# A change to a kernel

A Trainium2 kernel in Tile. Each change is traced through the code before it is run; then its result is given, and at the end why.

## The inputs

From the reference program:

~~~python
D_MODEL = 1024
BATCH = 1
SEQ = 512
DEPTH = 1
HEAD_DIM = 64
D_MIX = D_MODEL
SWA_WIDTH = D_MIX // 2
MOBA_WIDTH = D_MIX - SWA_WIDTH
SWA_Q_HEADS = SWA_WIDTH // HEAD_DIM
SWA_KV_HEADS = 2
SWA_KV_WIDTH = SWA_KV_HEADS * HEAD_DIM
MOBA_HEADS = MOBA_WIDTH // HEAD_DIM
N_HEADS_TOTAL = SWA_Q_HEADS + MOBA_HEADS
WINDOW = 128
SWA_BLOCK = 128
MOBA_BLOCK = 256
MOBA_TOPK = 3
MOBA_QCHUNK = 32
NUM_BUCKETS = 32
MAX_DISTANCE = 1024
PLE_DIM = 256
RMS_EPS = 1e-6
IN_SPLITS = (SWA_WIDTH, SWA_KV_WIDTH, SWA_KV_WIDTH, SWA_WIDTH,
             MOBA_WIDTH, MOBA_WIDTH, MOBA_WIDTH, MOBA_WIDTH)
IN_COLS = sum(IN_SPLITS)
kernel_name = "hybrid_swa_sink_moba_t5bias_ple"
_drawn_inputs = setup_inputs
def setup_inputs(seed: int = 0) -> dict:
    key = jax.random.key(seed)
    ks = jax.random.split(key, 12)
    f32 = jnp.float32
    return {
        "x": jax.random.normal(ks[0], (BATCH, SEQ, D_MODEL), f32),
        "p": jax.random.normal(ks[1], (DEPTH, BATCH, SEQ, PLE_DIM), f32),
        "norm_in": 1.0 + 0.02 * jax.random.normal(ks[2], (DEPTH, D_MODEL), f32),
        "w_in": jax.random.normal(ks[3], (DEPTH, D_MODEL, IN_COLS), f32) * D_MODEL ** -0.5,
        "sinks": 0.5 * jax.random.normal(ks[4], (DEPTH, SWA_Q_HEADS), f32),
        "rel_bias": 0.5 * jax.random.normal(ks[5], (NUM_BUCKETS, N_HEADS_TOTAL), f32),
        "w_out": jax.random.normal(ks[6], (DEPTH, D_MIX, D_MODEL), f32) * D_MIX ** -0.5,
        "ple_norm": 1.0 + 0.02 * jax.random.normal(ks[7], (DEPTH, D_MODEL), f32),
        "w_ple_gate": jax.random.normal(ks[8], (DEPTH, D_MODEL, D_MODEL), f32) * D_MODEL ** -0.5,
        "w_ple_proj": jax.random.normal(ks[9], (DEPTH, PLE_DIM, D_MODEL), f32) * (0.5 * PLE_DIM ** -0.5),
        "final_norm": 1.0 + 0.02 * jax.random.normal(ks[10], (D_MODEL,), f32),
    }
def setup_inputs(seed=0):
    import zlib
    import numpy as np
    out = dict(_drawn_inputs(seed))
    spreads = {}
    factors = {'norm_in': 8.0,
     'sinks': 54.619,
     'ple_norm': 64.0,
     'final_norm': 8.539,
     'p': 7.411,
     'w_ple_gate': 8.0,
     'w_ple_proj': 7.444}
    for name, (base, spread) in spreads.items():
        noise = np.random.default_rng([zlib.crc32(name.encode()), seed]).standard_normal(out[name].shape)
        drawn = base * np.exp(spread * noise) if base else spread * noise
        out[name] = __import__('jax').numpy.asarray(drawn.astype(out[name].dtype))
    for name, factor in factors.items():
        out[name] = (out[name] * factor).astype(out[name].dtype)
    return out
~~~

## The kernel

This version passes the check below.

~~~python
import math
from collections import deque
from contextlib import ExitStack
import concourse.bass as bass
import concourse.tile as tile
from concourse import mybir
from concourse.masks import make_identity
from concourse._compat import with_exitstack
F32 = mybir.dt.float32
BF16 = mybir.dt.bfloat16
F32R = mybir.dt.float32r
AF = mybir.ActivationFunctionType
ALU = mybir.AluOpType
P = 128
SEQ = 512
D = 1024
NT = SEQ // P
KC = D // P
DH = 64
HA = 8
HB = 8
NBUCK = 32
PLE = 256
EPS = 1e-6
RD = D ** -0.5
SCALE = DH ** -0.5
NEG = -1.0e30
JB = 640
JA = 384
JT = JB + JA
MANUAL = {mybir.EngineType.PE, mybir.EngineType.SP}
C_AQ, C_AK, C_AG, C_BQ, C_BK, C_BV, C_BG = 0, 512, 768, 1280, 1792, 2304, 2816
@with_exitstack
def hybrid_layer_kernel(
    ctx: ExitStack,
    tc: tile.TileContext,
    x: bass.AP,
    p: bass.AP,
    norm_in: bass.AP,
    w_in: bass.AP,
    sinks: bass.AP,
    rel_bias: bass.AP,
    w_out: bass.AP,
    ple_norm: bass.AP,
    w_ple_gate: bass.AP,
    w_ple_proj: bass.AP,
    final_norm: bass.AP,
    onehot: bass.AP,
    out: bass.AP,
):
    nc = tc.nc
    x2d = x.rearrange("b (t p) d -> (b t) p d", p=P)
    p2d = p.rearrange("l b (t p) d -> (l b t) p d", p=P)
    o2d = out.rearrange("b (t p) d -> (b t) p d", p=P)
    wi = w_in.rearrange("l (k p) c -> p (l k) c", p=P)
    wo = w_out.rearrange("l (k p) c -> p (l k) c", p=P)
    wg = w_ple_gate.rearrange("l (k p) c -> p (l k) c", p=P)
    wp = w_ple_proj.rearrange("l (k p) c -> p (l k) c", p=P)
    def bcast(ap, n):
        return bass.AP(tensor=ap.tensor, offset=ap.offset, ap=[[0, P], [1, n]])
    PS = bass.MemoryType.PSUM
    cpool = ctx.enter_context(tc.tile_pool(name="cpool", bufs=1))
    wraw = ctx.enter_context(tc.tile_pool(name="wraw", bufs=2))
    whl = ctx.enter_context(tc.tile_pool(name="whl", bufs=2))
    hpool = ctx.enter_context(tc.tile_pool(name="hpool", bufs=1))
    small = ctx.enter_context(tc.tile_pool(name="small", bufs=5))
    dram = ctx.enter_context(tc.tile_pool(name="dram", bufs=1, space=bass.MemoryType.DRAM))
    psum = ctx.enter_context(tc.tile_pool(name="psum", bufs=2, space=PS))
    ctx.enter_context(tc.manual_schedule(engines=MANUAL))
    def bank(shape, name, tag):
        return psum.tile(shape, F32, name=name, tag=tag)
    def tok(t):
        return slice(t * P, (t + 1) * P)
    class Weights:
        def __init__(self, name, srcs, a=KC, pool=None, cuts=4, engines="AD"):
            self.name, self.srcs, self.a, self.cuts, self.engines = name, srcs, a, cuts, engines
            self.pool = pool or whl
            self.done, self.raw, self.flat = 0, None, None
        def load(self):
            if self.raw is not None:
                return
            self.raw = wraw.tile([P, 2048], F32, name="raw_" + self.name, tag="raw")
            v = self.raw.rearrange("p (a b) -> p a b", a=self.a)
            o = 0
            for s in self.srcs:
                nc.sync.dma_start(v[:, :, o:o + s.shape[2]], s)
                o += s.shape[2]
        def split(self):
            self.load()
            if self.flat is None:
                hi = self.pool.tile([P, 2048], F32R, name="hi_" + self.name, tag="whi")
                lo = self.pool.tile([P, 2048], F32R, name="lo_" + self.name, tag="wlo")
                self.flat = hi, lo
                self.hi = hi.rearrange("p (a b) -> p a b", a=self.a)
                self.lo = lo.rearrange("p (a b) -> p a b", a=self.a)
            if self.done == self.cuts:
                return
            hi, lo = self.flat
            w = 2048 // self.cuts
            sl = slice(self.done * w, (self.done + 1) * w)
            nc.scalar.activation(hi[:, sl], self.raw[:, sl], AF.Copy)
            e = nc.gpsimd if self.engines[1] == "P" and self.done % 2 else nc.vector
            e.tensor_sub(lo[:, sl], self.raw[:, sl], hi[:, sl].bitcast(F32))
            self.done += 1
        def finish(self):
            while self.done < self.cuts:
                self.split()
    def add_part(r, part):
        s = small.tile([P, 1], F32, name="rs")
        nc.gpsimd.tensor_add(s, epst if r is None else r, part)
        return s
    def rstd(r):
        s = small.tile([P, 1], F32, name="rs3")
        nc.gpsimd.tensor_tensor(s, r, mhalf, op=ALU.pow)
        return s
    def three(acc, sh, sl, mh, ml, first, last):
        nc.tensor.matmul(acc, sh, mh, start=first, stop=False)
        nc.tensor.matmul(acc, sh, ml, start=False, stop=False)
        nc.tensor.matmul(acc, sl, mh, start=False, stop=last)
    def split_T(hi, lo, src):
        nc.scalar.activation(hi, src, AF.Copy)
        nc.vector.tensor_sub(lo, src, hi.bitcast(F32))
    ident = cpool.tile([P, P], F32, name="ident")
    rev = cpool.tile([P, P], F32, name="rev")
    mhalf = cpool.tile([P, 1], F32, name="mhalf")
    epst = cpool.tile([P, 1], F32, name="epst")
    nsink = cpool.tile([P, HA], F32, name="nsink")
    d_tab = dram.tile([HA + HB, JT], F32, name="d_tab")
    acts = hpool.tile([P, KC, 2, SEQ], F32R, name="acts")
    ple = hpool.tile([P, NT, D], F32, name="ple")
    def chunk(name, cols, **kw):
        return Weights(name, [wi[:, :, c:c + n] for c, n in cols], **kw)
    w_akv = chunk("akv", [(C_AK, 256)], engines="AP")
    w_qg = [chunk(f"aqg{c}", [(C_AQ + c * P, P), (C_AG + c * P, P)]) for c in range(4)]
    w_bv = [chunk(f"bv{n}", [(C_BV + n * 256, 256)]) for n in range(2)]
    w_bkq = [chunk(f"bkq{n}", [(C_BK + n * P, P), (C_BQ + n * P, P)]) for n in range(4)]
    w_bg = [chunk(f"bg{n}", [(C_BG + n * 256, 256)]) for n in range(2)]
    def wide(src, n, name, pool=None):
        ns = slice(n * 512, (n + 1) * 512)
        return [Weights(f"{name}{n}{a}", [src[:, a * 4:(a + 1) * 4, ns]], a=4, pool=pool) for a in range(2)]
    with ExitStack() as ph1:
        ph1.enter_context(tc.manual_schedule())
        xp = ph1.enter_context(tc.tile_pool(name="xp", bufs=2))
        cp1 = ph1.enter_context(tc.tile_pool(name="cp1", bufs=1))
        warm = cp1.tile([P, 512], BF16, name="warm")
        nc.vector.memset(warm, 0.0)
        first = cp1.tile([P, 1], F32, name="first")
        nc.scalar.activation(first, warm[:, 0:1], AF.Copy)
        accw = bank([P, 512], "accw", "o")
        def warm_up(n):
            for _ in range(n):
                nc.tensor.matmul(accw, warm[:, 0:P], warm, start=True, stop=True)
        warm_up(4)
        p_sb = cp1.tile([P, NT, PLE], F32, name="p_sb")
        pv = p.rearrange("l b (t p) d -> p (l b t) d", p=P)
        wraw_p = cp1.tile([P, 2, 2, 512], F32, name="wraw_p")
        g_in = cp1.tile([P, D], F32, name="g_in")
        x_sb = [xp.tile([P, D], F32, name="x_t", bufs=NT) for t in range(NT)]
        nc.sync.dma_start(p_sb[:, 0:1], pv[:, 0:1])
        nc.sync.dma_start(wraw_p[:, 0, 0], wp[:, 0, 0:512])
        nc.sync.dma_start(p_sb[:, 1:], pv[:, 1:])
        nc.sync.dma_start(wraw_p[:, 0, 1], wp[:, 1, 0:512])
        nc.sync.dma_start(x_sb[0], x2d[0])
        nc.sync.dma_start(g_in, bcast(norm_in, D))
        nc.sync.dma_start(wraw_p[:, 1], wp[:, :, 512:1024])
        for t in range(1, NT):
            nc.sync.dma_start(x_sb[t], x2d[t])
        w_akv.load()
        relx = cp1.tile([DH, P], F32, name="relx")
        oh = cp1.tile([P, JT], F32, name="oh")
        nc.gpsimd.memset(relx, 0.0)
        nc.gpsimd.memset(relx[NBUCK:NBUCK + 1, 0:HA + HB], NEG)
        nc.sync.dma_start(relx[0:NBUCK, 0:HA + HB], rel_bias)
        nc.sync.dma_start(oh, onehot)
        nc.sync.dma_start(nsink, bcast(sinks, HA))
        w_qg[0].load()
        make_identity(nc, ident)
        nc.gpsimd.memset(mhalf, -0.5)
        nc.gpsimd.memset(epst, EPS)
        nc.gpsimd.memset(rev, 0.0)
        nc.gpsimd.affine_select(out=rev, in_=rev, pattern=[[1, P]], compare_op=ALU.not_equal, fill=1.0,
                                base=1 - P, channel_multiplier=1)
        def bias_tables():
            relr = cp1.tile([P, P], F32R, name="relr")
            ohr = cp1.tile([P, JT], F32R, name="ohr")
            tab = cp1.tile([HA + HB, JT], F32, name="tab")
            nc.gpsimd.tensor_scalar_mul(nsink, nsink, -1.0)
            nc.scalar.activation(relr[0:DH, :], relx, AF.Copy)
            nc.vector.tensor_sub(relr[DH:P, :], relx, relr[0:DH, :].bitcast(F32))
            nc.vector.tensor_copy(ohr, oh)
            def mm():
                for n in range(2):
                    acc = bank([P, 512], "acc_tab", "S")
                    ns = slice(n * 512, (n + 1) * 512)
                    nc.tensor.matmul(acc, relr, ohr[:, ns], start=True, stop=True)
                    nc.scalar.activation(tab[:, ns], acc[0:HA + HB, :], AF.Copy)
                nc.scalar.dma_start(d_tab, tab)
            return mm
        wph = whl.tile([P, 2, 2, 512], F32R, name="wph", tag="whi")
        wpl = whl.tile([P, 2, 2, 512], F32R, name="wpl", tag="wlo")
        pTh = cp1.tile([P, 2, SEQ], F32R, name="pTh")
        pTl = cp1.tile([P, 2, SEQ], F32R, name="pTl")
        def p_trans(t0, n):
            tp = bank([P, 2, n * P], "tp", "tp")
            for k in range(2):
                for t in range(n):
                    nc.tensor.transpose(tp[:, k, tok(t)], p_sb[:, t0 + t, k * P:(k + 1) * P], ident)
            ts_ = slice(t0 * P, (t0 + n) * P)
            split_T(pTh[:, :, ts_], pTl[:, :, ts_], tp)
        hts, rx = {}, {}
        def x_square(t):
            sq = xp.tile([P, D], F32, name="sq", bufs=1)
            ssq = small.tile([P, 1], F32, name="ssq")
            nc.scalar.activation(sq, x_sb[t], AF.Square, scale=RD, accum_out=ssq)
            rx[t] = rstd(add_part(None, ssq))
        def x_norm(t):
            hts[t] = xp.tile([P, D], F32, name="h_t")
            for n in range(2):
                ns = slice(n * 512, (n + 1) * 512)
                nc.vector.scalar_tensor_tensor(hts[t][:, ns], x_sb[t][:, ns], rx[t], g_in[:, ns],
                                               op0=ALU.mult, op1=ALU.mult)
        def x_trans(t):
            for half in range(2):
                tp = bank([P, 4, P], "tpx", "tp")
                for k in range(4):
                    kk = half * 4 + k
                    nc.tensor.transpose(tp[:, k, :], hts[t][:, kk * P:(kk + 1) * P], ident)
                ks = slice(half * 4, half * 4 + 4)
                split_T(acts[:, ks, 0, tok(t)], acts[:, ks, 1, tok(t)], tp)
        pacc = {}
        def ple_mm(t, n):
            acc = pacc[t, n] = bank([P, 512], "acc_ple", "acc")
            for k in range(2):
                three(acc, pTh[:, k, tok(t)], pTl[:, k, tok(t)], wph[:, n, k], wpl[:, n, k],
                      k == 0, k == 1)
        def ple_out(t, n):
            dst = ple[:, t, n * 512:(n + 1) * 512]
            if t % 2 == 1:
                nc.scalar.activation(dst, pacc[t, n], AF.Copy)
            else:
                nc.vector.tensor_copy(dst, pacc[t, n])
        def split_ple(n, k):
            split_T(wph[:, n, k], wpl[:, n, k], wraw_p[:, n, k])
        p_trans(0, 1)
        warm_up(3)
        split_ple(0, 0)
        p_trans(1, 2)
        p_trans(3, 1)
        split_ple(0, 1)
        ple_mm(0, 0)
        ple_mm(1, 0)
        x_square(0)
        ple_out(0, 0)
        ple_mm(2, 0)
        ple_out(1, 0)
        x_norm(0)
        ple_mm(3, 0)
        split_ple(1, 0)
        split_ple(1, 1)
        ple_out(2, 0)
        x_square(1)
        x_trans(0)
        ple_out(3, 0)
        ple_mm(0, 1)
        x_square(2)
        x_norm(1)
        ple_out(0, 1)
        ple_mm(1, 1)
        x_trans(1)
        x_square(3)
        x_norm(2)
        ple_out(1, 1)
        ple_mm(2, 1)
        x_trans(2)
        x_norm(3)
        ple_out(2, 1)
        w_akv.split()
        ple_mm(3, 1)
        w_akv.split()
        x_trans(3)
        ple_out(3, 1)
        w_akv.split()
        w_akv.split()
        tables = bias_tables()
    opool = ctx.enter_context(ExitStack())
    with ExitStack() as ph2:
        def pool(name, bufs):
            return ph2.enter_context(tc.tile_pool(name=name, bufs=bufs, reuse_waits="tile"))
        op = pool("op", 1)
        vp = pool("vp", 1)
        qp = pool("qp", 4)
        kp = pool("kp", 4)
        bp = pool("bp", 4)
        sp = pool("sp", 6)
        pp = pool("pp", 4)
        xa = pool("xa", 2)
        O = [op.tile([P, SEQ], F32, name=f"O_{c}") for c in range(8)]
        G = {}
        Va = vp.tile([P, NT, 2, 2, DH], F32R, name="Va")
        Vb = vp.tile([P, NT, HB, 2, DH], F32R, name="Vb")
        def toep(head, swa):
            if swa:
                b = bp.tile([P, 2, 256], F32, name="b_a", tag="b")
                src = bass.AP(tensor=d_tab.tensor, offset=d_tab.offset + head * JT + JB,
                              ap=[[1, P], [JT, 2], [1, 256]])
            else:
                b = bp.tile([P, 512], F32, name="b_b", tag="b")
                src = bass.AP(tensor=d_tab.tensor, offset=d_tab.offset + (HA + head) * JT,
                              ap=[[1, P], [1, 512]])
            nc.scalar.dma_start(b, src)
            return b
        stream = deque()
        held = []
        def add(cost, fn):
            stream.append((cost, fn))
        def block(pieces, evac):
            for n, f in enumerate(pieces):
                add(1, f)
                if n == 0 and held:
                    add(0, held.pop())
            held.append(evac)
        def run(n):
            while stream and (n > 0 or stream[0][0] == 0):
                c, f = stream.popleft()
                n -= c
                f()
        def run_all():
            while stream:
                stream.popleft()[1]()
        def proj_T(w, c0, evac):
            box = []
            def piece(k):
                def f():
                    if k == 0:
                        box.append(bank([P, 512], "acc", "acc"))
                    cs = slice(c0, c0 + P)
                    acc = box[0]
                    nc.tensor.matmul(acc, w.hi[:, k, cs], acts[:, k, 0, :], start=k == 0, stop=False)
                    nc.tensor.matmul(acc, w.hi[:, k, cs], acts[:, k, 1, :], start=False, stop=False)
                    nc.tensor.matmul(acc, w.lo[:, k, cs], acts[:, k, 0, :], start=False, stop=k == KC - 1)
                return f
            block([piece(k) for k in range(KC)], lambda: evac(box[0]))
        def proj_v(w, n, t):
            box = []
            def piece(k2):
                def f():
                    if k2 == 0:
                        box.append(bank([P, 256], "accv", "acc"))
                    for k in (2 * k2, 2 * k2 + 1):
                        three(box[0], acts[:, k, 0, tok(t)], acts[:, k, 1, tok(t)], w.hi[:, k, :], w.lo[:, k, :],
                              k == 0, k == KC - 1)
                return f
            def evac():
                av = box[0].rearrange("p (h d) -> p h d", d=DH)
                split_T(Vb[:, t, n * 4:(n + 1) * 4, 0, :], Vb[:, t, n * 4:(n + 1) * 4, 1, :], av)
            block([piece(k) for k in range(KC // 2)], evac)
        def prefetch(w_next, w_load):
            items = list(stream)
            at = [i for i, (c, _) in enumerate(items) if c == 1][-16:]
            stream.clear()
            for i, it in enumerate(items):
                if i in at:
                    j = at.index(i)
                    if j == 0:
                        add(0, w_next.load)
                        if w_load:
                            add(0, w_load.load)
                    if j % 4 == 1:
                        add(0, w_next.split)
                stream.append(it)
        def make_q(store, acc):
            ar = acc.rearrange("p (i n) -> p i n", n=P)[:, :, ::-1]
            for s in range(2):
                q = qp.tile([P, NT, P], F32R, name="q", tag="q")
                a, b = slice(s * DH, s * DH + DH), slice(DH - s * DH, P - s * DH)
                nc.scalar.activation(q[a], ar[a], AF.Copy, scale=SCALE)
                nc.vector.scalar_tensor_tensor(q[b], ar[a], SCALE, q[a].bitcast(F32),
                                               op0=ALU.mult, op1=ALU.subtract)
                store.append(q)
        def make_k(store, acc):
            for s in range(2):
                kt = kp.tile([P, 2, SEQ], F32R, name="kt", tag="kt")
                a, b = slice(s * DH, s * DH + DH), slice(DH - s * DH, P - s * DH)
                split_T(kt[a, 0, :], kt[a, 1, :], acc[a, :])
                nc.gpsimd.dma_start(kt[b], kt[a])
                store.append(kt)
        def make_va(acc):
            vT = xa.tile([P, SEQ], F32, name="vT", tag="aux")
            nc.vector.tensor_copy(vT, acc)
            tpv = bank([P, NT, 2, DH], "tpv", "tp")
            def f():
                for t in range(NT):
                    nc.tensor.transpose(tpv[:, t].rearrange("p g d -> p (g d)"), vT[:, tok(t)], ident)
                split_T(Va[:, :, :, 0, :], Va[:, :, :, 1, :], tpv)
            items = list(stream)
            stream.clear()
            stream.extend(items[:2] + [(0, f)] + items[2:])
        def raw_g(c, acc):
            g = op.tile([P, SEQ], F32, name=f"G_{c}", tag=f"G_{c % 4}")
            if c < 7:
                nc.scalar.activation(g, acc, AF.Copy)
            else:
                nc.vector.tensor_copy(g, acc)
            G[c] = g
        def silu_gate(c):
            sg = xa.tile([P, SEQ], F32, name="sg", tag="aux")
            nc.scalar.activation(sg, G[c], AF.Sigmoid)
            nc.vector.tensor_mul(sg, sg, G[c])
            nc.gpsimd.tensor_mul(O[c], O[c], sg)
        def swa_scores(c, i, q, kt, bias):
            lo_k = 0 if i else P
            w = 256 - lo_k
            k0 = (i - 1) * P + lo_k
            S = bank([P, 2, 256], "S", "S")
            st = sp.tile([P, 2, 260], F32, name="st", tag="st")
            nm = small.tile([P, 2], F32, name="nm")
            sm = small.tile([P, 2], F32, name="sm")
            ri = small.tile([P, 2], F32, name="ri")
            nc.gpsimd.tensor_copy(st[:, :, 256], nsink[:, 2 * c:2 * c + 2])
            for s in range(2):
                for j in range(2):
                    nc.tensor.matmul(S[:, s, lo_k:], q[s][:, i, :], kt[:, j, k0:k0 + w],
                                     start=j == 0, stop=j == 1)
            for s in range(2):
                nc.vector.tensor_tensor_reduce(st[:, s, lo_k:256], S[:, s, lo_k:], bias[:, s, lo_k:], -1.0,
                                               nsink[:, 2 * c + s:2 * c + s + 1], ALU.add, ALU.min,
                                               nm[:, s:s + 1])
                nc.scalar.activation(st[:, s, lo_k:257], st[:, s, lo_k:257], AF.Exp,
                                     bias=nm[:, s:s + 1], scale=-1.0, accum_out=sm[:, s:s + 1])
            def norm():
                nc.vector.reciprocal(ri, sm)
                for s in range(2):
                    nc.vector.tensor_scalar_mul(st[:, s, lo_k:256], st[:, s, lo_k:256], ri[:, s:s + 1])
            return st, norm
        def swa_trans(i, st):
            tp = bank([P, 2, 2, P], "tp2", "tp")
            b0 = 0 if i else 1
            for b in range(b0, 2):
                for s in range(2):
                    nc.tensor.transpose(tp[:, b, s, :], st[:, s, tok(b)], rev)
            pt = pp.tile([P, 2, 2, 2 * P], F32R, name="pta", tag="pt")
            tpf = tp.rearrange("p b s q -> p b (s q)")
            return lambda: split_T(pt[:, 0, b0:, :], pt[:, 1, b0:, :], tpf[:, b0:, :]), pt
        def swa_av(c, i, pt, oacc):
            steps = [(b, j) for b in range(0 if i else 1, 2) for j in range(2)]
            for n, (b, j) in enumerate(steps):
                nc.tensor.matmul(oacc[:, i % 2, :], Va[:, i - 1 + b, c // 2].rearrange("p a d -> p (a d)"),
                                 pt[:, j, b, :], start=n == 0, stop=n == len(steps) - 1)
        def swa_evac(c, i2, oacc):
            aux = xa.tile([DH, 512], F32, name="aux", tag="aux")
            nc.scalar.activation(aux, oacc[DH:P].rearrange("p i n -> p (i n)"), AF.Copy)
            of = oacc.rearrange("p i (s q) -> p i s q", s=2)
            av = aux.rearrange("p (i s q) -> p i s q", i=2, s=2)
            for s in range(2):
                dst = O[c][s * DH:(s + 1) * DH, i2 * 256:(i2 + 1) * 256].rearrange("p (i q) -> p i q", i=2)
                nc.vector.tensor_add(dst, of[0:DH, :, s, :], av[:, :, s, :])
        def moba_scores(h, i, q, kt, bias):
            w = (i + 1) * P
            S = bank([P, 512], "Sb", "S")
            st = sp.tile([P, 520], F32, name="stb", tag="st")
            nm = small.tile([P, 1], F32, name="nmb")
            sm = small.tile([P, 1], F32, name="smb")
            ri = small.tile([P, 1], F32, name="rib")
            for j in range(2):
                nc.tensor.matmul(S[:, :w], q[:, i, :], kt[:, j, :w], start=j == 0, stop=j == 1)
            nc.vector.tensor_tensor_reduce(st[:, :w], S[:, :w], bias[:, 512 - w:], -1.0, 1.0e38,
                                           ALU.add, ALU.min, nm)
            nc.scalar.activation(st[:, :w], st[:, :w], AF.Exp, bias=nm, scale=-1.0, accum_out=sm)
            def norm():
                nc.vector.reciprocal(ri, sm)
                nc.vector.tensor_scalar_mul(st[:, :w], st[:, :w], ri)
            return st, norm
        GRP = ([0], [1], [2, 3])
        def moba_trans(g, sts):
            tp = bank([P, 512], "tpb", "tp")
            o = 0
            for j in GRP[g]:
                for i in range(j, NT):
                    nc.tensor.transpose(tp[:, o:o + P], sts[i][:, tok(j)], rev)
                    o += P
            pt = pp.tile([P, 2, 512], F32R, name="pt", tag="pt")
            return lambda: split_T(pt[:, 0, :o], pt[:, 1, :o], tp[:, :o]), pt
        def moba_av(h, g, pt, oacc):
            o = 0
            for j in GRP[g]:
                w = SEQ - j * P
                for l in range(2):
                    nc.tensor.matmul(oacc[:, j * P:], Vb[:, j, h].rearrange("p a d -> p (a d)"),
                                     pt[:, l, o:o + w], start=j == 0 and l == 0, stop=j == 3 and l == 1)
                o += w
        def moba_evac(h, oacc):
            c, s = 4 + h // 2, h % 2
            aux = xa.tile([DH, 512], F32, name="auxb", tag="aux")
            nc.scalar.activation(aux, oacc[DH:P, :], AF.Copy)
            nc.vector.tensor_add(O[c][s * DH:(s + 1) * DH, :], oacc[0:DH, :], aux)
        ka, qa, kb, qb = [], {c: [] for c in range(4)}, {n: [] for n in range(4)}, {n: [] for n in range(4)}
        proj_T(w_akv, 0, lambda acc: make_k(ka, acc))
        add(0, tables)
        proj_T(w_akv, P, make_va)
        prefetch(w_qg[0], w_qg[1])
        order = w_qg + [w_bv[0], w_bkq[0], w_bkq[1], w_bkq[2], w_bv[1], w_bkq[3]] + w_bg
        late = wide(wo, 0, "wo")
        nxt = {id(w): order[n + 1] if n + 1 < len(order) else late[0] for n, w in enumerate(order)}
        nx2 = {id(w): (order + late)[n + 2] for n, w in enumerate(order)}
        def ahead(w):
            prefetch(nxt[id(w)], nx2[id(w)])
        for c in range(4):
            w = w_qg[c]
            proj_T(w, 0, lambda acc, c=c: make_q(qa[c], acc))
            proj_T(w, P, lambda acc, c=c: raw_g(c, acc))
            ahead(w)
        def bv(n):
            for t in range(NT):
                proj_v(w_bv[n], n, t)
            ahead(w_bv[n])
        def bkq(n):
            proj_T(w_bkq[n], 0, lambda acc: make_k(kb[n], acc))
            proj_T(w_bkq[n], P, lambda acc: make_q(qb[n], acc))
            ahead(w_bkq[n])
        bv(0)
        bkq(0)
        bkq(1)
        bkq(2)
        bv(1)
        bkq(3)
        for n in range(2):
            for m in range(2):
                proj_T(w_bg[n], m * P, lambda acc, c=4 + 2 * n + m: raw_g(c, acc))
            ahead(w_bg[n])
        add(0, held.pop())
        class Pace:
            def __init__(self):
                self.owed = 0.0
            def __call__(self, n):
                self.owed += n
                k = int(self.owed)
                self.owed -= k
                run(k)
        pace = Pace()
        run(16 + 8 + 5)
        SW = 88 - 14
        per = SW / 16.0
        tq, aq_ = deque(), deque()
        biases = {0: toep(0, True), 1: toep(2, True)}
        oaccs = {}
        def swa_step(u):
            c, i = divmod(u, 4) if u is not None and u < 16 else (None, None)
            norm = None
            if c is not None:
                if i == 0 and c + 2 < 4:
                    biases[c + 2] = toep(2 * (c + 2), True)
                st, norm = swa_scores(c, i, qa[c], ka[c // 2], biases[c])
            pace(per * 0.4)
            sp_ = None
            if norm:
                norm()
            if tq:
                c1, i1, st1 = tq.popleft()
                sp_, pt = swa_trans(i1, st1)
                sp_()
            pace(per * 0.4)
            if aq_:
                c2, i2, pt2 = aq_.popleft()
                if i2 % 2 == 0:
                    oaccs[c2] = bank([P, 2, 256], "oacc", "o")
                swa_av(c2, i2, pt2, oaccs[c2])
                if i2 % 2 == 1:
                    swa_evac(c2, i2 // 2, oaccs[c2])
            if c is not None:
                tq.append((c, i, st))
            if sp_:
                aq_.append((c1, i1, pt))
            pace(per * 0.2)
        for u in range(16):
            swa_step(u)
        bb = {h: toep(h, False) for h in range(2)}
        per = 7.0
        swa_step(16)
        swa_step(16)
        for c in range(4):
            silu_gate(c)
        run(8)
        left = sum(c for c, _ in stream)
        per = (left - 10) / 32.0
        sts, ptq, ob = {}, deque(), {}
        def moba_step(m):
            h, i = divmod(m, 4)
            norm = None
            if h < HB:
                if i == 0 and h + 2 < HB:
                    bb[h + 2] = toep(h + 2, False)
                st, norm = moba_scores(h, i, qb[h // 2][h % 2], kb[h // 2][h % 2], bb[h])
                sts[h, i] = st
            pace(per * 0.4)
            if norm:
                norm()
            new = None
            if h > 0 and i > 0 and h - 1 < HB:
                sp_, pt = moba_trans(i - 1, [sts[h - 1, k] for k in range(NT)])
                sp_()
                new = (h - 1, i - 1, pt)
            pace(per * 0.4)
            if ptq:
                h2, g2, pt2 = ptq.popleft()
                if g2 == 0:
                    ob[h2] = bank([P, 512], "oaccb", "o")
                moba_av(h2, g2, pt2, ob[h2])
                if g2 == 2:
                    moba_evac(h2, ob[h2])
            if new:
                ptq.append(new)
            pace(per * 0.2)
        for m in range(32):
            moba_step(m)
        per = 2.0
        for m in range(32, 38):
            moba_step(m)
            if m == 33:
                for c in (4, 5):
                    silu_gate(c)
        run_all()
        for c in range(KC):
            if c >= 6:
                silu_gate(c)
            split_T(acts[:, c, 0, :], acts[:, c, 1, :], O[c])
    with ExitStack() as ph3:
        def pool3(name, bufs):
            return ph3.enter_context(tc.tile_pool(name=name, bufs=bufs, reuse_waits="tile"))
        whl2 = pool3("whl2", 2)
        xq = pool3("xq", 1)
        ep = pool3("ep", 2)
        g_ple = xq.tile([P, D], F32, name="g_ple")
        nc.sync.dma_start(g_ple, bcast(ple_norm, D))
        g_fin = xq.tile([P, D], F32, name="g_fin")
        nc.sync.dma_start(g_fin, bcast(final_norm, D))
        x2 = []
        for t in range(NT):
            x_t = xq.tile([P, D], F32, name=f"x2_{t}")
            nc.sync.dma_start(x_t, x2d[t])
            x2.append(x_t)
        h2 = xq.tile([P, KC, 2, SEQ], F32R, name="h2")
        ssq = {}
        w_late = [late, wide(wo, 1, "wo", whl2), wide(wg, 0, "wg"), wide(wg, 1, "wg", whl2)]
        flat_late = [w for pair in w_late for w in pair]
        split_seq = deque(w for w in flat_late for _ in range(4))
        def ahead3(n):
            for _ in range(n):
                if split_seq:
                    w = split_seq.popleft()
                    w.split()
                    nx = flat_late.index(w) + 1
                    if w.done == w.cuts and nx + 1 < len(flat_late):
                        flat_late[nx + 1].load()
        def square(t, key, cols):
            sq = ep.tile([P, 512], F32, name="sq2", tag="sq", bufs=1)
            ss = small.tile([P, 1], F32, name="ssq2", bufs=12)
            w = cols.stop - cols.start
            nc.scalar.activation(sq[:, :w], x2[t][:, cols], AF.Square, scale=RD, accum_out=ss)
            ssq[t, key] = add_part(ssq.get((t, key)), ss)
        def half(n):
            return slice(n * 512, (n + 1) * 512)
        def row_piece(acc, src, w, t, k, cols=slice(0, 512)):
            ww = w[k // 4]
            three(acc, src[:, k, 0, tok(t)], src[:, k, 1, tok(t)], ww.hi[:, k % 4, cols], ww.lo[:, k % 4, cols],
                  k == 0, k == KC - 1)
        def x2_evac(t, n, acc):
            nc.vector.tensor_add(x2[t][:, half(n)], acc, x2[t][:, half(n)])
            square(t, 0, half(n))
        h2t = {}
        def h2_norm(t):
            r = rstd(ssq[t, 0])
            h2t[t] = ep.tile([P, D], F32, name="h2_t", tag="row")
            for n in range(2):
                nc.vector.scalar_tensor_tensor(h2t[t][:, half(n)], x2[t][:, half(n)], r, g_ple[:, half(n)],
                                               op0=ALU.mult, op1=ALU.mult)
        def h2_trans(t):
            for hf in range(2):
                tp = bank([P, 4, P], "tp3", "tp")
                for k in range(4):
                    kk = hf * 4 + k
                    nc.tensor.transpose(tp[:, k, :], h2t[t][:, kk * P:(kk + 1) * P], ident)
                ks = slice(hf * 4, hf * 4 + 4)
                split_T(h2[:, ks, 0, tok(t)], h2[:, ks, 1, tok(t)], tp)
        for w in late:
            while split_seq and split_seq[0] is w:
                ahead3(1)
        accs = [bank([P, 512], "acc3", "S" if t < 2 else "acc") for t in range(NT)]
        for k in range(KC):
            for t in range(NT):
                row_piece(accs[t], acts, w_late[0], t, k)
            ahead3(1)
        tags = deque(["o", "o", "acc", "acc", "S", "S"] * 3)
        pend = [lambda t=t: x2_evac(t, 0, accs[t]) for t in range(NT)]
        for f in pend:
            f()
        trans_q = deque()
        for t in range(NT):
            acc = bank([P, 512], "acc4", tags.popleft())
            for k in range(KC):
                row_piece(acc, acts, w_late[1], t, k)
                if k == 7 and trans_q:
                    h2_trans(trans_q.popleft())
                if k % 4 == 3:
                    ahead3(1)
            x2_evac(t, 1, acc)
            h2_norm(t)
            trans_q.append(t)
        def g_evac(t, cols, acc, w):
            sg = ep.tile([P, 512], F32, name="sg3", tag="sg")
            nc.scalar.activation(sg[:, :w], acc, AF.Sigmoid)
            nc.vector.tensor_mul(sg[:, :w], sg[:, :w], ple[:, t, cols])
            nc.vector.tensor_add(x2[t][:, cols], x2[t][:, cols], sg[:, :w])
            square(t, 1, cols)
        def finish(t):
            r = rstd(ssq[t, 1])
            for m in range(2):
                y = ple[:, t, half(m)]
                if m == 0:
                    nc.vector.tensor_scalar_mul(y, y, r)
                else:
                    nc.scalar.activation(y, y, AF.Copy, scale=r)
                nc.sync.dma_start(o2d[t][:, half(m)], y)
        done = deque()
        ph3.enter_context(tc.manual_schedule())
        for n in range(2):
            for t in range(NT):
                last = n == 1 and t == NT - 1
                parts = [slice(0, 512)] if not last else [slice(0, 256), slice(256, 512)]
                for cols in parts:
                    w = cols.stop - cols.start
                    acc = bank([P, 512], "acc5", tags.popleft())
                    for k in range(KC):
                        row_piece(acc[:, :w], h2, w_late[2 + n], t, k, cols)
                        if k == 7 and trans_q:
                            h2_trans(trans_q.popleft())
                        if k % 4 == 3:
                            ahead3(2)
                    full = slice(n * 512 + cols.start, n * 512 + cols.stop)
                    g_evac(t, full, acc[:, :w], w)
                    nc.vector.tensor_mul(ple[:, t, full], x2[t][:, full], g_fin[:, full])
                    if done:
                        finish(done.popleft())
                if n == 1:
                    done.append(t)
        finish(done.popleft())
_INS = ["x", "p", "norm_in", "w_in", "sinks", "rel_bias", "w_out", "ple_norm", "w_ple_gate", "w_ple_proj",
        "final_norm"]
_OUTS = [((1, 512, 1024), "float32")]
def _onehot():
    import numpy as np
    n = np.arange(SEQ)
    large = 16 + np.floor(np.log(np.maximum(n, 1) / 16.0) / math.log(64.0) * 16 + 1e-9).astype(np.int64)
    bucket = np.where(n < 16, n, np.minimum(large, NBUCK - 1))
    oh = np.zeros((2, DH, JT), np.float32)
    for j in range(JB):
        d = 511 - j
        oh[:, bucket[d] if d >= 0 else NBUCK, j] = 1.0
    for j in range(JA):
        d = 255 - j
        oh[:, bucket[d] if 0 <= d < 128 else NBUCK, JB + j] = 1.0
    return oh.reshape(P, JT)
def kernel(**inputs):
    import numpy as _np
    import concourse.bacc as _bacc
    import concourse.tile as _tile
    from concourse import mybir as _mybir
    from concourse.bass_utils import run_bass_kernel_spmd as _run
    nc = _bacc.Bacc("TRN2", target_bir_lowering=False, num_devices=1)
    arrays, args = {}, []
    vals = [(name, inputs[name]) for name in _INS] + [("onehot", _onehot())]
    for name, v in vals:
        a = _np.ascontiguousarray(v)
        arrays[f"in_{name}_dram"] = a
        args.append(nc.dram_tensor(f"in_{name}_dram", a.shape, _mybir.dt.from_np(a.dtype), kind="ExternalInput").ap())
    for i, (shape, dtype) in enumerate(_OUTS):
        dt = _mybir.dt.from_np(_np.dtype(dtype))
        args.append(nc.dram_tensor(f"out_{i}_dram", shape, dt, kind="ExternalOutput").ap())
    with _tile.TileContext(nc) as tc:
        hybrid_layer_kernel(tc, *args)
    r = _run(nc, [arrays], core_ids=[0])
    got = tuple(r.results[0][f"out_{i}_dram"] for i in range(len(_OUTS)))
    return got[0]
~~~

## The check

Each version is built for the chip and then run in the instruction-level simulator with its race detector on. The run must end, and the outputs must be finite and agree with the reference within bounds. A version can fail by a data race, a semaphore race, a deadlock, NaN or inf, wrong values, a read of memory that it has not written, or a refusal by the build. The simulator fills memory that was never written with NaN and refuses most reads of bytes that still belong to an earlier tile. Tile gives a tile its slot at its first write; tiles of one tag take their slots in the order in which the code first writes them, while other ready work may be reordered; a deadlock over slots is found when the kernel is built.

## Change 1, to the kernel above

~~~diff
--- before.py
+++ after.py
@@ -28,7 +28,7 @@
 JB = 640
 JA = 384
 JT = JB + JA
-MANUAL = {mybir.EngineType.PE, mybir.EngineType.SP}
+MANUAL = None
 C_AQ, C_AK, C_AG, C_BQ, C_BK, C_BV, C_BG = 0, 512, 768, 1280, 1792, 2304, 2816
 @with_exitstack
 def hybrid_layer_kernel(
~~~

### Trace

1. The diff has one hunk. `MANUAL` goes from `{PE, SP}` to `None`. Its only use is `ctx.enter_context(tc.manual_schedule(engines=MANUAL))`, which covers phase 2 and the first part of phase 3. No shape, index, tag, bank count or byte size changes; only the set of engines kept in code order does.

2. What does `engines=None` select? The builder's signature is not printed. The code also calls `tc.manual_schedule()` bare, in phase 1 and late in phase 3. The natural reading is that None is that default, meaning every engine is kept in code order. Under it ACT, DVE and Pool can no longer reorder in phase 2, and a slot wait at the head of an engine blocks everything behind it. Data dependencies follow code order either way, so values do not change; slots are the question.

3. Tag `acc`, 2 banks: `block` runs the held evacuation right after piece 0 of the next block. Two accumulators are live at most, and the third is first written after the first was read. This closes.

4. Tags `G_0..3`, 1 slot each: `raw_g(4)` needs G[0] read by `silu_gate(0)`. Stream positions by cost are akv 1-16, qg 17-80, bv0 81-96, bkq0 97-112, bkq1 113-128, bkq2 129-144, bv1 145-160, bkq3 161-176, bg 177-208. The gates are issued after 29 + 74 + 14 = 117 units, well before 177. This closes.

5. Tag `q`, 4 slots: `make_q(qa[2])` runs at 57, and the last read of qa[0] is at u=3, about 42. bkq2's q runs at 145, and qb[0][1] is last read at m=7. MoBA starts at 117 + 8 = 125 with left = 83 and per = 73/32 = 2.28125; after m=7 it stands at 125 + 18.25 = 143. The read comes first, so this closes.

6. Tag `kt`, 4 slots: first writes are ka0, ka1 (cost 9), kb0_0, kb0_1 (105), kb1_0, kb1_1 (121, ka freed at u=15, about 98), then kb2_0, kb2_1 after piece 137. When is 137 reached? It is 12 units past 125. After m=4 the sum is 11.41, so 11 pieces have run. The first `pace(per * 0.4)` of m=5 makes it 12.32, so piece 137 and its cost-0 `make_k(kb[2])` run there, before `norm()` and `moba_trans` of m=5. A float shortfall of one unit gives left = 84 and 13.49 against 13, at the same place.

7. Which slots are free at that point? kb0_0 serves h=0, m=0..3, so it is free and kb2_0 takes it. kb1_0 and kb1_1 wait for h=2 and 3. kb0_1 serves h=1, m=4..7, so its reads at m=6 and m=7 are still ahead in the code. kb2_1's first write is ACT's `nc.scalar.activation(hi, src, AF.Copy)` in `split_T(kt[a, 0, :], ...)`, and it must wait for PE's score matmul of m=7.

8. Can PE reach m=7 without ACT? PE does the m=5 transposes (h=0's `sts` are done), then the m=6 scores; their S bank was read by DVE at m=4, so they go through. It next meets `moba_av(h2, g2, pt2, ob[h2])` in m=6 for (0, 0), popped from `ptq` after m=5's append. That pt is written by `split_T(pt[:, 0, :o], pt[:, 1, :o], tp[:, :o])` called by `sp_()` in m=5, which sits behind the kb2_1 write on ACT. DVE's half is likewise behind the kb2_1 subtraction, which needs ACT's hi. With ACT and DVE kept in code order, nothing overtakes.

9. The cycle is: ACT's kb2_1 write waits for PE's m=7 scores; PE's m=7 scores stand behind m=6's `moba_av`; that needs ACT's pt split of m=5; that stands behind the kb2_1 write. With ACT and DVE free, as before the edit, the pt split and exps may pass the blocked write, so the old version escapes.

10. Tag `rs`, 5 slots, in phase 3: four partial sums live plus one new make five, and each add frees one. This closes.

11. Weighing: no race, NaN or wrong-value path appears, since dependencies are still tracked. The slot cycle at kb2_1 is certain once all engines keep code order, and the build should find it. The remaining doubt is the meaning of `None`. The forecast is a deadlock.

Verdict before the run: it deadlocks (chance of passing: 8 in 100).

### Result

The version deadlocked.

~~~text
DeadlockException: Deadlock detected!
Tile raw_bg0_1748 (needed by I-1749, InstDMACopy from kernel.py::86) is waiting for a slot of tag 'raw' of pool 'wraw' (bufs=2); all of that tag's slots are held by raw_bkq3_1563, raw_bv1_1441.
Tile kt_1657 (needed by I-1658, InstActivation from kernel.py::121) is waiting for a slot of tag 'kt' (without tag= or offset=, a tile's tag is its name) of pool 'kp' (bufs=4); all of that tag's slots are held by kt_1399, kt_1508, kt_1512, kt_1653.
If the tiles on a line above must be live at the same time, raise bufs= for their tag or give some of them another tag.
  line 778, in kernel: with _tile.TileContext(nc) as tc:
~~~

## Trying a fix

Step 9 found this cycle: `kt_1657` is kb2_1, and `kt_1399`, `kt_1508`, `kt_1512`, `kt_1653` are kb0_1, kb1_0, kb1_1, kb2_0. `raw_bg0_1748` waits for `raw_bv1_1441`, whose splits follow `make_k(kb[2])`. A fifth `kt` slot is needed; `pp` can give 4096 bytes.

~~~diff
--- before.py
+++ after.py
@@ -290,8 +290,8 @@
         vp = pool("vp", 1)
         qp = pool("qp", 4)
-        kp = pool("kp", 4)
+        kp = pool("kp", 5)
         bp = pool("bp", 4)
         sp = pool("sp", 6)
-        pp = pool("pp", 4)
+        pp = pool("pp", 3)
         xa = pool("xa", 2)
         O = [op.tile([P, SEQ], F32, name=f"O_{c}") for c in range(8)]
~~~

At kb2_1 five `kt` tiles are live, so five slots need no later read; kb[3] comes at m=19, after kb1's reads. A `kt` and a `pt` each take 4096 bytes per partition, so the phase's total stays. At most two `pt` are live, so three suffice. Tags `st`, `b`, `q`, `aux`, `raw` and `whi` also fit in code order. What remains is a miscounted tag that the first cycle hid. Chance of passing: 88 in 100.

The patched version passed the check.

The run confirms that five `kt` and three `pt` slots suffice with `MANUAL = None`; the patched version was not run on a chip. Neither hunk was tried alone, so whether the space for a fifth `kt` slot had to come from `pp` is not shown. The patch removes the slot cycle and gives up one spare `pt` slot. "whose splits follow" is half true: two of bv1's four splits come before `make_k(kb[2])`. "needed" holds only for this stream order.

## Why change 1 failed

The rule comes from the message: a tile waits for a slot of its tag. Where the engines involved keep code order, a first write must not need a read that comes later in the code, when work behind that write feeds that read. Before the change ScalarE and VectorE were outside `MANUAL`, so the split of m=5 could pass the blocked write.

On a chip. The build stops while the instructions are being ordered, so no program exists and nothing reaches a chip.

The trace in hindsight. The forecast was right, for the right cause. Steps 6 to 9 decided it, and the recount of their numbers agrees.

Step 8 has one false phrase: after the m=6 scores PE "next meets" `moba_av`. The `moba_trans` of m=6 and projection pieces come between; they can go through, so the cycle stands.

Step 2 read `None` as all engines by analogy with the bare call, the builder not being printed; the deadlock supports it. The trace did not follow tag `raw`, whose wait is a consequence: the patched version passes with `wraw` unchanged.

To carry over. When a change puts more engines into code order, walk each small slot pool for a first write issued before the last read of the tile it replaces, and check whether work behind that write feeds that read.
